# A change to a kernel

A Trainium2 kernel in Tile. Each change is traced through the code before it is run; then its result is given, and at the end why.

## The inputs

From the reference program:

~~~python
D_MODEL = 2048
BATCH = 1
SEQ = 256
DEPTH = 1
PLE_DIM = 256
N_HEADS = 16
HEAD_DIM = 128
D_ATTN = N_HEADS * HEAD_DIM
D_RNN = ((4 * D_MODEL // 3 + 255) // 256) * 256
N_RNN_BLOCKS = 16
RNN_BLOCK = D_RNN // N_RNN_BLOCKS
CONV_WIDTH = 4
LRU_C = 8.0
D_FF = ((8 * D_MODEL + 3 * 256 - 1) // (3 * 256)) * 256
Q_BLOCK = 128
EPS = 1e-6
IN_WIDTHS = (D_RNN, D_RNN, D_ATTN, D_ATTN, D_ATTN, D_MODEL, D_MODEL)
D_IN = sum(IN_WIDTHS)
IN_SPLIT_POINTS = tuple(int(v) for v in np.cumsum(IN_WIDTHS)[:-1])
DEPTH_2 = 2
D_MIX = D_MODEL
A_HEADS = 4
A_HEAD_DIM = 128
A_QK_HALF = A_HEAD_DIM // 2
D_A = A_HEADS * A_HEAD_DIM
B_HEADS = 8
B_HEAD_DIM = 128
D_B = B_HEADS * B_HEAD_DIM
DILATED_PATTERNS = ((128, 1), (512, 4), (2048, 16))
D_C = D_MIX - D_A - D_B
CONV_WIDTH_2 = 31
BLOCK = 128
N_BUCKETS = 32
MAX_DISTANCE = 2048
N_ATTN_HEADS = A_HEADS + B_HEADS
ALPHA = (2 * DEPTH_2) ** 0.25
BETA = (8 * DEPTH_2) ** -0.25
EPS_2 = 1e-5
D_IN_2 = sum(IN_SIZES)
def setup_inputs(seed=0):
    out = dict(first_inputs(seed))
    for name, value in second_inputs(seed + 1).items():
        if name != "x":
            out[name + "_2"] = value
    return out
def setup_inputs(seed=0):
    import zlib
    import numpy as np
    out = dict(_drawn_inputs(seed))
    spreads = {}
    factors = {'g_mix': 5.259,
     'b_rg_a': 8.0,
     'b_rg_x': 8.0,
     'q_gain': 8.0,
     'k_gain': 8.0,
     'g_ffn': 4.262,
     'g_ple': 27.907,
     'diff_lambda_2': 6.755,
     'diff_head_gain_2': 43.367,
     'conv_b_2': 8.0,
     'conv_ln_g_2': 41.856,
     'conv_ln_b_2': 38.124}
    for name, (base, spread) in spreads.items():
        noise = np.random.default_rng([zlib.crc32(name.encode()), seed]).standard_normal(out[name].shape)
        drawn = base * np.exp(spread * noise) if base else spread * noise
        out[name] = __import__('jax').numpy.asarray(drawn.astype(out[name].dtype))
    for name, factor in factors.items():
        out[name] = (out[name] * factor).astype(out[name].dtype)
    return out
~~~

## The kernel

This version passes the check below. Parts that the changes do not touch are left out, as marked.

~~~python
import math
from collections import deque
from contextlib import ExitStack
import numpy as np
import concourse.bass as bass
from concourse import mybir
from concourse._compat import with_exitstack
F32 = mybir.dt.float32
F32R = mybir.dt.float32r
AF = mybir.ActivationFunctionType
OP = mybir.AluOpType
AX = mybir.AxisListType
T = 256
D = 2048
KD = D // 128
D_RNN = 2816
KR = D_RNN // 128
RNN_BLOCK = 176
H1 = 16
D_FF = 5632
KF = D_FF // 128
EPS = 1e-6
EPS_2 = 1e-5
LRU_C = 8.0
DEPTH_2 = 2
A_H, B_H = 4, 8
TAPS = 31
ALPHA = (2 * DEPTH_2) ** 0.25
N_BUCKETS = 32
MAX_DISTANCE = 2048
NEG = -1e30
G = 8
LA = 3
N_CHUNKS = 7852
NT = -(-N_CHUNKS // G)
COL_XR, COL_GR, COL_Q, COL_K, COL_V, COL_GA, COL_GB = 0, 22, 44, 60, 76, 92, 108
C2_AQ, C2_AK, C2_AV, C2_AG = 0, 4, 8, 12
C2_BQ, C2_BK, C2_BV, C2_BG = 16, 24, 32, 40
C2_CU, C2_CGLU, C2_CG = 48, 52, 56
VW = 512
VEC = {}
def _vec_layout():
    at = 0
    for name, n in (
        ("g_mix", KD), ("conv_w", 4 * KR), ("conv_b", KR), ("b_rg_a", KR), ("b_rg_x", KR),
        ("lru_lambda", KR), ("q_gain", 1), ("k_gain", 1), ("g_ffn", KD), ("g_ple", KD),
        ("head_gain0", 1), ("head_gain1", 1), ("dw0", 4 * TAPS), ("dw1", 4 * TAPS),
        ("cb0", 4), ("cb1", 4), ("clg0", 4), ("clg1", 4), ("clb0", 4), ("clb1", 4),
        ("ln0", 2 * KD), ("ln1", 2 * KD), ("lam0", 256), ("lam1", 256),
    ):
        VEC[name] = (at, n)
        at += n
    return at
NV = _vec_layout()
def rg_span(m):
    lo = (m * 128) // RNN_BLOCK * RNN_BLOCK
    hi = min(((m * 128 + 127) // RNN_BLOCK + 1) * RNN_BLOCK, D_RNN)
    return range(lo // 128, (hi - 1) // 128 + 1)
@with_exitstack
def hybrid_kernel(ctx, tc, wst, xin, pin, vec, cst, relb, onehot, out, order):
    nc = tc.nc
    V, S, PE = nc.vector, nc.scalar, nc.tensor
    fix = ctx.enter_context(tc.tile_pool(name="fix", bufs=1))
    pool = ctx.enter_context(tc.tile_pool(name="pool", bufs=1))
    wp = ctx.enter_context(tc.tile_pool(name="wp", bufs=1))
    ps = ctx.enter_context(tc.tile_pool(name="ps", bufs=1, space=bass.MemoryType.PSUM))
    dram = ctx.enter_context(tc.tile_pool(name="dram", bufs=1, space=bass.MemoryType.DRAM))
    ctx.enter_context(tc.manual_schedule(engines={mybir.EngineType.PE}))
    SETS = {AF.Ln: "natural_log_exp_and_others", AF.Exp: "natural_log_exp_and_others",
            AF.Sigmoid: "sigmoid_and_others", AF.Tanh: "sigmoid_and_others",
            AF.Silu: "silu_and_others", AF.Sqrt: "sqrt_and_others",
            AF.Gelu_apprx_tanh: "gelu_apprx_tanh_and_others"}
    epoch = {"set": None, "ins": []}
    after = mybir.DependencyInfo(mybir.DependencyClass.NoSync, mybir.DependencyReason.DATA)
    def act(o, i, func, **kw):
        if func not in SETS:
            return S.activation(o, i, func, **kw)
        if SETS[func] != epoch["set"]:
            p = S.preload_act_table_set(SETS[func]).ins
            for q in epoch["ins"]:
                tc.add_manual_dep(p, q.name, after, reason="table order")
            epoch["set"], epoch["ins"] = SETS[func], [p]
        r = S.activation(o, i, func, **kw)
        tc.add_manual_dep(r.ins, epoch["ins"][0].name, after, reason="table order")
        epoch["ins"].append(r.ins)
        return r
    uid = [0]
    def nm(s):
        uid[0] += 1
        return f"{s}_{uid[0]}"
    def ct(dt=F32, cols=256):
        return pool.tile([128, cols], dt, name=nm("c"), tag="c", bufs=107)
    def wt(cols=384):
        return pool.tile([128, cols], F32, name=nm("w"), tag="w", bufs=11)
    def st(cols=2):
        return pool.tile([128, cols], F32, name=nm("s"), tag="s", bufs=24)
    def pm(cols=256):
        return ps.tile([128, cols], F32, name=nm("pm"), tag="mm", bufs=4)
    def pa(cols=512):
        return ps.tile([128, cols], F32, name=nm("pa"), tag="at", bufs=2)
    def pst(cols=512):
        return ps.tile([128, cols], F32, name=nm("pst"), tag="st", bufs=2)
    x = fix.tile([128, KD, T], F32, name="x")
    sv = fix.tile([128, NV], F32, name="sv")
    cs = fix.tile([128, 640], F32, name="cs")
    gm = fix.tile([128, KD], F32, name="gm")
# ... lines 107 to 110 left out
    onesD = fix.tile([128, 128], F32, name="onesD")
    ones5 = fix.tile([128, 128], F32, name="ones5")
    ones1 = fix.tile([128, 128], F32, name="ones1")
    negones = fix.tile([128, 128], F32, name="negones")
    e6 = fix.tile([128, 1], F32, name="e6")
    e5 = fix.tile([128, 1], F32, name="e5")
    one = fix.tile([128, 1], F32, name="one")
# ... lines 118 to 121 left out
    def vcol(name, j=0):
        at, n = VEC[name]
        assert j < n
        return sv[:, at + j:at + j + 1]
    hi_t, lo_t = {}, {}
    state = {"prep": LA + 1}
    def prep(t):
        raw = wp.tile([128, G * 128], F32, name=nm("raw"), tag="raw", bufs=LA + 2)
        nc.sync.dma_start(raw, wst[t])
        h = wp.tile([128, G * 128], F32R, name=nm("whi"), tag="whi", bufs=LA + 1)
        lo = wp.tile([128, G * 128], F32R, name=nm("wlo"), tag="wlo", bufs=LA + 1)
        n = 2 if t == 0 else 1
        for j in range(n):
            s = slice(j * G * 128 // n, (j + 1) * G * 128 // n)
            with tc.high_priority():
                act(h[:, s], raw[:, s], AF.Copy)
                V.tensor_tensor(lo[:, s], raw[:, s], h[:, s].bitcast(F32), op=OP.subtract)
        hi_t[t], lo_t[t] = h, lo
    def wnext(key, kr, mc, n=1):
        i = len(order)
        t, c = divmod(i, G)
        assert c + n <= G
        while state["prep"] <= min(t + LA, NT - 1):
            prep(state["prep"])
            state["prep"] += 1
        for j in range(n):
            order.append((key, kr, mc + j))
        for old in [o for o in hi_t if o < t]:
            del hi_t[old], lo_t[old]
        s = slice(c * 128, (c + n) * 128)
        return hi_t[t][:, s], lo_t[t][:, s]
    def mm3(o, w, a, first, last):
        wh, wl = w
        ah, al = a
        PE.matmul(o, wh, ah, start=first, stop=False)
        PE.matmul(o, wh, al, start=False, stop=False)
        PE.matmul(o, wl, ah, start=False, stop=last)
    sides = deque()
    def nothing():
        pass
    def side(n=1):
        for _ in range(n):
            if sides:
                sides.popleft()()
    def flush():
        while sides:
            sides.popleft()()
    def proj(key, mc, ops, krs=None, cols=256):
        o = pm(cols)
        krs = list(krs if krs is not None else range(len(ops)))
        for j, (kr, a) in enumerate(zip(krs, ops)):
            mm3(o, wnext(key, kr, mc), a, j == 0, j == len(ops) - 1)
        return o
    def proj4(keys, ops, cols=256, hooks={}):
        os = [pm(cols) for _ in keys]
        for kr, a in enumerate(ops):
            if kr in hooks:
                hooks[kr]()
            for o, (key, mc) in zip(os, keys):
                mm3(o, wnext(key, kr, mc), a, kr == 0, kr == len(ops) - 1)
        return os
    def vproj(key, mc, ops, scale_cols, sides_between=True):
        os = [pm(512) for _ in range(2)]
        for kr, (ah, al) in enumerate(ops):
            wh, wl = wnext(key, kr, mc, 4)
            first, last = kr == 0, kr == len(ops) - 1
            for b, o in enumerate(os):
                tb = slice(b * 128, (b + 1) * 128)
                PE.matmul(o, ah[:, tb], wh, start=first, stop=False)
                PE.matmul(o, ah[:, tb], wl, start=False, stop=False)
                PE.matmul(o, al[:, tb], wh, start=False, stop=last)
            if sides_between and kr % 4 == 3:
                side()
        v = []
        for b, o in enumerate(os):
            row = []
            for j in range(2):
                t = ct()
                src = o[:, j * 256:(j + 1) * 256]
                if scale_cols is None:
                    act(t, src, AF.Copy)
                else:
                    act(t, src, AF.Copy, scale=scale_cols[:, b:b + 1])
                row += [t[:, 0:128], t[:, 128:256]]
            v.append(row)
        return v
    def split(src):
        h, lo = ct(F32R), ct(F32R)
        act(h, src, AF.Copy)
        V.tensor_tensor(lo, src, h.bitcast(F32), op=OP.subtract)
        return h, lo
    def split_g(src, gcol):
        h, lo = ct(F32R), ct(F32R)
        act(h, src, AF.Copy, scale=gcol)
        V.scalar_tensor_tensor(lo, src, gcol, h.bitcast(F32), op0=OP.mult, op1=OP.subtract)
        return h, lo
    def rsqrt(ms, eps, mk):
        y0, s = mk(), mk()
        act(y0, ms, AF.Ln, bias=eps_t[eps])
        act(y0, y0, AF.Exp, scale=-0.5)
        epoch["ins"].append(act(s, y0, AF.Square).ins)
        V.scalar_tensor_tensor(s, ms, eps, s, op0=OP.add, op1=OP.mult)
        V.tensor_scalar(s, s, -0.5, 1.5, op0=OP.mult, op1=OP.add)
        V.tensor_tensor(y0, y0, s, op=OP.mult)
        return y0
    def add_sq(acc, src, first, E=V):
        if first:
            return act(acc, src, AF.Square)
        t = ct()
        r = act(t, src, AF.Square)
        E.tensor_tensor(acc, acc, t, op=OP.add)
        return r
    def rms_scale(acc):
        p = pst()
        PE.matmul(p[:, :256], onesD, acc, start=True, stop=True)
        return rsqrt(p[:, :256], EPS, ct)
    for t in range(KD // 2):
        if t <= LA:
            prep(t)
        nc.sync.dma_start(x[:, 2 * t:2 * t + 2], xin[:, 2 * t:2 * t + 2])
    ops, acc = [], ct()
    for k in range(KD):
        h, lo = ct(F32R), ct(F32R)
        V.tensor_scalar(h, x[:, k], gm[:, k:k + 1], None, op0=OP.mult)
        behind = V.scalar_tensor_tensor(lo, x[:, k], gm[:, k:k + 1], h.bitcast(F32), op0=OP.mult, op1=OP.subtract)
        ops.append((h, lo))
        with tc.high_priority():
            behind_s = add_sq(acc, x[:, k], k == 0, nc.gpsimd)
    rr = {}
    def late_loads():
        nc.sync.dma_start(sv, vec)
        nc.sync.dma_start(cs, cst[:, :640])
    def token_scale():
        rr["R"] = rms_scale(acc)
        pc = pst()
        for b in range(2):
            PE.matmul(pc[:, 2 * b:2 * b + 2], acc[:, b * 128:(b + 1) * 128], onesD[:, 0:2], start=True, stop=True)
        rr["Rc"] = rsqrt(pc[:, 0:4:2], EPS, st)
    first4 = proj4([("w_in", COL_XR), ("w_in", COL_GR), ("w_in", COL_XR + 1), ("w_in", COL_GR + 1)], ops,
                   hooks={3: late_loads, 13: token_scale})
    R, Rc = rr["R"], rr["Rc"]
    sp = pool.tile([128, KR], F32, name="sp")
    cneg = pool.tile([128, KR], F32, name="cneg")
    cpos = pool.tile([128, KR], F32, name="cpos")
# ... lines 266 to 270 left out
    qscale = pool.tile([128, 1], F32, name="qscale")
# ... lines 272 to 276 left out
    V.tensor_tensor(sp, sp, cpos, op=OP.add)
    V.tensor_scalar(cneg, sp, -LRU_C, None, op0=OP.mult)
    V.tensor_scalar(cpos, sp, LRU_C, None, op0=OP.mult)
    nlams, gcols = [], []
    for layer in range(DEPTH_2):
        lam_init = 0.8 - 0.6 * math.exp(-0.3 * layer)
        nlam, gcol = fix.tile([128, 1], F32, name=f"nlam{layer}"), fix.tile([128, 1], F32, name=f"gcol{layer}")
# ... lines 284 to 289 left out
        V.tensor_tensor(nlam, ls[:, 1:2], ls[:, 0:1], op=OP.subtract)
        V.tensor_scalar(nlam, nlam, -lam_init, None, op0=OP.add)
        V.tensor_scalar(gcol, vcol(f"head_gain{layer}"), 1.0 - lam_init, None, op0=OP.mult)
        nlams.append(nlam)
        gcols.append(gcol)
    stack.close()
    xc, xcs, gr, rt, it, yr = {}, {}, {}, {}, {}, {}
    def xr_job(m):
        o = first4[2 * m] if m < 2 else proj("w_in", COL_XR + m, ops)
        pad = wt(259)
        V.memset(pad[:, 0:3], 0.0)
        with tc.high_priority():
            V.tensor_tensor(pad[:, 3:259], o, R, op=OP.mult)
        c = ct()
        V.tensor_scalar(c, pad[:, 0:256], vcol("conv_w", m), vcol("conv_b", m), op0=OP.mult, op1=OP.add)
        for k in range(1, 4):
            V.scalar_tensor_tensor(c, pad[:, k:k + 256], vcol("conv_w", k * KR + m), c, op0=OP.mult, op1=OP.add)
        xc[m], xcs[m] = c, split(c)
    def gr_job(m):
        o = first4[2 * m + 1] if m < 2 else proj("w_in", COL_GR + m, ops)
        gr[m] = ct()
        with tc.high_priority():
            V.tensor_tensor(gr[m], o, R, op=OP.mult)
    def rg_job(m):
        span = rg_span(m)
        for key, d, b in (("rg_a", rt, "b_rg_a"), ("rg_x", it, "b_rg_x")):
            o = proj(key, m, [xcs[k] for k in span], span)
            d[m] = ct()
            with tc.high_priority():
                act(d[m], o, AF.Copy)
        for k in [k for k in xcs if all(k not in rg_span(mm) for mm in range(m + 1, KR))]:
            del xcs[k]
    at = {}
    def lru(ms):
        tt = {}
        def sig(ms):
            for m in ms:
                act(rt[m], rt[m], AF.Sigmoid, bias=vcol("b_rg_a", m))
                act(it[m], it[m], AF.Sigmoid, bias=vcol("b_rg_x", m))
        def tanh():
            for m in ms:
                tt[m] = ct()
                act(tt[m], rt[m], AF.Tanh, scale=cpos[:, m:m + 1])
                V.tensor_tensor(it[m], it[m], xc.pop(m), op=OP.mult)
        def decay():
            for m in ms:
                act(rt[m], rt[m], AF.Exp, scale=cneg[:, m:m + 1])
                s = ct()
                act(s, rt[m], AF.Square)
                V.scalar_tensor_tensor(tt[m], s, 1.0, tt[m], op0=OP.add, op1=OP.mult)
        def gelu():
            for m in ms:
                act(gr[m], gr[m], AF.Gelu_apprx_tanh)
        def root():
            for m in ms:
                act(tt[m], tt[m], AF.Sqrt)
                V.tensor_tensor(it[m], it[m], tt[m], op=OP.mult)
        def scan(ms):
            for m in ms:
                V.tensor_tensor_scan(tt[m], rt[m], it[m], initial=0.0, op0=OP.mult, op1=OP.add)
                V.tensor_tensor(gr[m], gr[m], tt[m], op=OP.mult)
                yr[m] = split(gr[m])
                del gr[m], rt[m], it[m], tt[m]
        h = (len(ms) + 1) // 2
        sides.extend([lambda: sig(ms[:h]), lambda: sig(ms[h:]), tanh, decay, gelu, root,
                      lambda: scan(ms[:h]), lambda: scan(ms[h:])])
    ready, batch = 0, []
    for m in range(KR):
# ... lines 358 to 361 left out
        while ready < KR and rg_span(ready)[-1] <= m - (m < KR - 1):
            rg_job(ready)
            side()
            batch.append(ready)
            ready += 1
            if len(batch) == 4 or ready == KR:
                lru(tuple(batch))
                batch = []
    assert ready == KR
    gates = {}
    def gate_job(m, col):
        o = proj("w_in", col + m, ops)
        t = ct()
        with tc.high_priority():
            V.tensor_tensor(t, o, R, op=OP.mult)
        gates[m] = t
    for m in range(KD):
        gate_job(m, COL_GA)
        side()
    flush()
    for m in range(KD):
        act(gates[m], gates[m], AF.Sigmoid)
    yrl = [yr.pop(m) for m in range(KR)]
    for m in range(KD):
        o = proj("w_rnn_out", m, yrl)
        V.tensor_tensor(gates[m], o, gates[m], op=OP.mult)
    mixr = dict(gates)
    gates.clear()
    del yrl
    def head_norm(src, gcol):
        s = ct()
        act(s, src, AF.Square)
        p = pst()
        PE.matmul(p[:, :256], ones1, s, start=True, stop=True)
        return p
    def head_job(col, gcol):
        o = proj("w_in", col, ops)
        q = ct()
        with tc.high_priority():
            V.tensor_tensor(q, o, R, op=OP.mult)
        s = ct()
        act(s, q, AF.Square)
        def fin():
            p = pst()
            PE.matmul(p[:, :256], ones1, s, start=True, stop=True)
            r = rsqrt(p[:, :256], EPS, ct)
            V.scalar_tensor_tensor(q, q, gcol, r, op0=OP.mult, op1=OP.mult)
        return q, fin
    yo = {}
    def stick_stages(h, q, k, v0, v1):
        d = {}
        def s1():
            p = pa()
            PE.matmul(p[:, 0:256], k[:, 0:128], q, start=True, stop=True)
            PE.matmul(p[:, 256:384], k[:, 128:256], q[:, 128:256], start=True, stop=True)
            z, t = wt(), wt()
            V.tensor_tensor(z, p[:, :384], maskneg, op=OP.add)
            act(t, z, AF.Abs)
            act(t, t, AF.Exp, scale=-1.0)
            act(t, t, AF.Ln, bias=one)
            V.scalar_tensor_tensor(t, z, 0.0, t, op0=OP.max, op1=OP.add)
            d["z"], d["t"] = z, t
        def s2():
            p = pa()
            t, z = d["t"], d["z"]
            PE.matmul(p[:, 0:256], negtri, t[:, 0:256], start=True, stop=False)
            PE.matmul(p[:, 128:256], negones, t[:, 256:384], start=False, stop=True)
            PE.matmul(p[:, 256:384], negtri, t[:, 256:384], start=True, stop=True)
            V.tensor_tensor(z, p[:, :384], z, op=OP.add)
            act(z, z, AF.Exp)
        def s3():
            p = pa()
            w = d["z"]
            PE.matmul(p[:, 0:256], v0, w[:, 0:256], start=True, stop=False)
            PE.matmul(p[:, 128:256], v1, w[:, 256:384], start=False, stop=True)
            yo[h] = split(p[:, 0:256])
            d.clear()
        return s1, s2, s3
    def interleave(stages):
        n = len(stages)
        k = len(stages[0])
        def step(i):
            for j in range(k - 1, -1, -1):
                if 0 <= i - 2 * j < n:
                    stages[i - 2 * j][j]()
        return [lambda i=i: step(i) for i in range(n + 2 * (k - 1))]
    for g in range(4):
        qs, ks = [], []
        late = []
        for lst, col, gc in ((qs, COL_Q, qscale), (ks, COL_K, vcol("k_gain"))):
            for j in range(4):
                q, fin = head_job(col + 4 * g + j, gc)
                lst.append(q)
                side()
                late.append(fin)
                if len(late) > 1:
                    late.pop(0)()
        v = vproj("w_in", COL_V + 4 * g, ops, Rc)
        late.pop(0)()
        flush()
        sides.extend(interleave([stick_stages(4 * g + j, qs[j], ks[j], v[0][j], v[1][j]) for j in range(4)]))
    del qs, ks, v, q, fin
    for m in range(KD):
        gate_job(m, COL_GB)
        side()
    flush()
    for m in range(KD):
        act(gates[m], gates[m], AF.Sigmoid)
    del ops
    yol = [yo.pop(h) for h in range(H1)]
    mix = []
    for m in range(KD):
        o = proj("w_attn_out", m, yol)
        V.tensor_tensor(gates[m], o, gates[m], op=OP.mult)
        V.tensor_tensor(gates[m], gates[m], mixr[m], op=OP.add)
        mix.append(split(gates[m]))
    gates.clear()
    mixr.clear()
    del yol
    ops = []
    acc = ct()
    for m in range(KD):
        o = proj("w_o", m, mix)
        V.tensor_tensor(x[:, m], o, x[:, m], op=OP.add)
        ops.append(split_g(x[:, m], vcol("g_ffn", m)))
        add_sq(acc, x[:, m], m == 0)
    del mix
    R = None
    bias = {}
    scratch = dram.tile([A_H + B_H, 128, 384], F32, name="scratch")
    rel_sb = pool.tile([N_BUCKETS, A_H + B_H], F32, name="rel_sb")
    nc.gpsimd.dma_start(rel_sb, relb)
    bt = {}
    def bias_load():
        oh = pool.tile([N_BUCKETS, 384], F32, name="oh", tag="w", bufs=11)
        nc.gpsimd.dma_start(oh, onehot)
        la, lb = wt(), wt()
        nc.gpsimd.dma_start(la, cst[:, 640:1024])
        nc.gpsimd.dma_start(lb, cst[:, 1024:1408])
        bt.update(oh=oh, la=la, lb=lb)
    def bias_rows(h):
        bt[h] = pool.tile([N_BUCKETS, 128], F32, name=nm("rb"), tag="c", bufs=107)
        V.tensor_copy(bt[h], rel_sb[:, h:h + 1].to_broadcast([N_BUCKETS, 128]))
    def bias_head(h):
        p = pa()
        PE.matmul(p[:, :384], bt.pop(h), bt["oh"], start=True, stop=True)
        r = wt()
        V.tensor_tensor(r, p[:, :384], bt["la" if h < A_H else "lb"], op=OP.add)
        nc.gpsimd.dma_start(scratch[h], r)
        bias[h] = ct()
        sc = scratch[h]
        nc.gpsimd.dma_start(bias[h], bass.AP(tensor=sc.tensor, offset=sc.offset + 127, ap=[[383, 128], [1, 256]]))
    sides.append(bias_load)
    sides.append(lambda: bias_rows(0))
    for h in range(A_H + B_H):
        sides.append(lambda h=h: (bias_rows(h + 1) if h + 1 < A_H + B_H else None, bias_head(h)))
    half = KF // 2
    for hf in range(2):
        hid = []
        for f in range(half):
            m = hf * half + f
            og = proj("w_ffn_gu", m, ops)
            ou = proj("w_ffn_gu", KF + m, ops) if R is None else None
            R = R if ou is None else rms_scale(acc)
            s = ct()
# ... lines 527 to 530 left out
            V.tensor_tensor(s, ou, s, op=OP.mult)
            hid.append(split(s))
        if hf:
            ops2, acc = [], ct()
            del ops
            psplit = []
            for k in range(2):
                t = ct()
                nc.gpsimd.dma_start(t, pin[:, k])
                psplit.append(split(t))
        for m in range(KD):
            o = proj("w_ffn_down", m, hid, range(hf * half, (hf + 1) * half))
            t = ct()
            V.tensor_tensor(t, o, R, op=OP.mult)
            V.tensor_tensor(x[:, m], x[:, m], t, op=OP.add)
            if hf:
                ops2.append(split_g(x[:, m], vcol("g_ple", m)))
                add_sq(acc, x[:, m], m == 0)
        del hid
    flush()
    bt.clear()
    ops = ops2
    del ops2
    pp = []
    for m in range(KD):
        o = proj("w_ple_proj", m, psplit)
        t = ct()
        act(t, o, AF.Copy)
        pp.append(t)
    R = rms_scale(acc)
    nops = []
    for m in range(KD):
        o = proj("w_ple_gate", m, ops)
        t = ct()
        V.tensor_tensor(t, o, R, op=OP.mult)
        act(t, t, AF.Sigmoid)
        V.tensor_tensor(t, t, pp[m], op=OP.mult)
        V.tensor_tensor(x[:, m], x[:, m], t, op=OP.add)
        nops.append(split(x[:, m]))
    ops = nops
    del nops, pp, psplit
    def softmax(p, h, scale):
        s = wt()
        b = bias[h]
        V.scalar_tensor_tensor(s[:, 0:256], p[:, 0:256], scale, b, op0=OP.mult, op1=OP.add)
        V.scalar_tensor_tensor(s[:, 256:384], p[:, 256:384], scale, b[:, 128:256], op0=OP.mult, op1=OP.add)
        mx, l = st(), st()
        V.reduce_max(mx[:, 0:1], s[:, 0:256], axis=AX.X)
        V.reduce_max(mx[:, 1:2], s[:, 256:384], axis=AX.X)
        V.tensor_scalar(mx, mx, -1.0, None, op0=OP.mult)
        act(s[:, 0:256], s[:, 0:256], AF.Exp, bias=mx[:, 0:1], accum_out=l[:, 0:1])
        act(s[:, 256:384], s[:, 256:384], AF.Exp, bias=mx[:, 1:2], accum_out=l[:, 1:2])
        V.reciprocal(l, l)
        return s, l
    def scale_rows(s, l):
        V.tensor_scalar(s[:, 0:256], s[:, 0:256], l[:, 0:1], None, op0=OP.mult)
        V.tensor_scalar(s[:, 256:384], s[:, 256:384], l[:, 1:2], None, op0=OP.mult)
    def scores(q, k, lo, hi):
        p = pa()
        PE.matmul(p[:, 0:256], q[lo:hi, 128:256], k[lo:hi, :], start=True, stop=True)
        PE.matmul(p[:, 256:384], q[lo:hi, 0:128], k[lo:hi, 0:128], start=True, stop=True)
        return p
    def transposed(s):
        p = pa()
        PE.transpose(p[:, 0:128], s[:, 256:384], ident)
        PE.transpose(p[:, 128:256], s[:, 0:128], ident)
        PE.transpose(p[:, 256:384], s[:, 128:256], ident)
        w = wt()
        act(w, p[:, :384], AF.Copy)
        return w
    def weighted(w, v0, v1):
        p = pa()
        PE.matmul(p[:, 0:256], v0, w[:, 0:256], start=True, stop=False)
        PE.matmul(p[:, 128:256], v1, w[:, 256:384], start=False, stop=True)
        return p[:, 0:256]
    def dil_stages(h, q, k, v0, v1, res):
        d = {}
        def s1():
            d["s"], l = softmax(scores(q, k, 0, 128), A_H + h, 128.0 ** -0.5)
            scale_rows(d["s"], l)
        def s2():
            d["w"] = transposed(d.pop("s"))
        def s3():
            o = weighted(d.pop("w"), v0, v1)
            t = ct()
            V.tensor_copy(t, o)
            res[h] = t
        return s1, s2, s3
    def diff_stages(h, q, k, v0, v1, nlam, gcol, res):
        d = {}
        def s1():
            d["a"], l = softmax(scores(q, k, 0, 64), h, 64.0 ** -0.5)
            scale_rows(d["a"], l)
        def s1b():
            s, l = softmax(scores(q, k, 64, 128), h, 64.0 ** -0.5)
            a = d["a"]
            V.tensor_tensor(l, l, nlam.to_broadcast([128, 2]), op=OP.mult)
            V.scalar_tensor_tensor(a[:, 0:256], s[:, 0:256], l[:, 0:1], a[:, 0:256], op0=OP.mult, op1=OP.add)
            V.scalar_tensor_tensor(a[:, 256:384], s[:, 256:384], l[:, 1:2], a[:, 256:384], op0=OP.mult, op1=OP.add)
        def s2():
            d["w"] = transposed(d.pop("a"))
        def s3():
            o = weighted(d.pop("w"), v0, v1)
            t, s = ct(), ct()
            act(t, o, AF.Copy)
            act(s, o, AF.Square)
            d["t"], d["s"] = t, s
        def s4():
            t = d.pop("t")
            p = pst()
            PE.matmul(p[:, :256], ones1, d.pop("s"), start=True, stop=True)
            r = rsqrt(p[:, :256], EPS_2, ct)
            V.scalar_tensor_tensor(t, t, gcol, r, op0=OP.mult, op1=OP.mult)
            res[h] = t
        return s1, s1b, s2, s3, s4
    for layer in range(DEPTH_2):
        W = f"w_in_2_{layer}"
# ... lines 648 to 650 left out
        dq = deque()
        def folded(o):
            wgb = st()
            t = ct()
            with tc.high_priority():
                V.tensor_copy(wgb, o[:, 256:258])
                V.tensor_scalar(wgb[:, 0:1], wgb[:, 0:1], -1.0, None, op0=OP.mult)
                V.scalar_tensor_tensor(t, ln["mean"], wgb[:, 0:1], o[:, 0:256], op0=OP.mult, op1=OP.add)
            V.tensor_tensor(t, t, ln["r"], op=OP.mult)
            return t, wgb[:, 1:2]
        def glu(c, u, g):
            s = ct()
            act(s, g[0], AF.Sigmoid, **({} if g[1] is None else {"bias": g[1]}))
            pad = wt(286)
            V.memset(pad[:, 0:30], 0.0)
            if u[1] is None:
                V.tensor_tensor(pad[:, 30:286], u[0], s, op=OP.mult)
            else:
                V.scalar_tensor_tensor(pad[:, 30:286], u[0], u[1], s, op0=OP.add, op1=OP.mult)
            hp.append(pad)
            a = ct()
            cacc.append(a)
            def tap(k):
                wcol = vcol(f"dw{layer}", 4 * k + c)
                if k == 0:
                    V.tensor_scalar(a, pad[:, 0:256], wcol, vcol(f"cb{layer}", c), op0=OP.mult, op1=OP.add)
                else:
                    V.scalar_tensor_tensor(a, pad[:, k:k + 256], wcol, a, op0=OP.mult, op1=OP.add)
            for k in range(TAPS):
                dq.append(lambda k=k: tap(k))
        def bg(n):
            for _ in range(n):
                if dq:
                    dq.popleft()()
        if layer:
            o4 = proj4([(W, C2_CU), (W, C2_CGLU), (W, C2_CU + 1), (W, C2_CGLU + 1)], dgs, 258, {2: stats})
            o4 = [folded(o) for o in o4]
            ops = []
            for c in range(4):
                if c > 1:
                    o4 += [folded(proj(W, col + c, dgs, cols=258)) for col in (C2_CU, C2_CGLU)]
                glu(c, o4[2 * c], o4[2 * c + 1])
                for m in range(4 * c, 4 * c + 4):
                    normed(m, nc.gpsimd if m % 2 else V)
                    ops.append(split(x[:, m]))
            del dgs, o4
        else:
            for c in range(4):
                glu(c, (proj(W, C2_CU + c, ops), None), (proj(W, C2_CGLU + c, ops), None))
        def plain(col):
            o = proj(W, col, ops)
            t = ct()
            with tc.high_priority():
                act(t, o, AF.Copy)
            return t
        aq, ak = [], []
        for lst, col in ((aq, C2_AQ), (ak, C2_AK)):
            for j in range(A_H):
                lst.append(plain(col + j))
                bg(4)
        av = vproj(W, C2_AV, ops, None)
        bg(16)
        res_a, res_b = {}, {}
        sides.extend(interleave([diff_stages(h, aq[h], ak[h], av[0][h], av[1][h], nlam, gcol, res_a) for h in range(A_H)]))
        del aq, ak, av
        cn = {}
        def conv_sum():
            s = ct()
            V.tensor_tensor(s, cacc[0], cacc[1], op=OP.add)
            V.tensor_tensor(s, s, cacc[2], op=OP.add)
            V.tensor_tensor(s, s, cacc[3], op=OP.add)
            cn["s"] = s
        def conv_center():
            p = pst()
            PE.matmul(p[:, :256], ones5, cn.pop("s"), start=True, stop=True)
            for c in range(4):
                V.tensor_tensor(cacc[c], cacc[c], p[:, :256], op=OP.subtract)
            q = ct()
            for c in range(4):
                add_sq(q, cacc[c], c == 0)
            cn["q"] = q
        def conv_norm():
            p = pst()
            PE.matmul(p[:, :256], ones5, cn.pop("q"), start=True, stop=True)
            r = rsqrt(p[:, :256], EPS_2, ct)
            for c in range(4):
                V.tensor_tensor(cacc[c], cacc[c], r, op=OP.mult)
        for g in range(2):
            bq, bk = [], []
            for lst, col in ((bq, C2_BQ), (bk, C2_BK)):
                for j in range(4):
                    lst.append(plain(col + 4 * g + j))
                    bg(5 if g == 0 else 4)
                    side()
            bv = vproj(W, C2_BV + 4 * g, ops, None)
            bg(16)
            assert not sides
            seq = interleave([dil_stages(4 * g + j, bq[j], bk[j], bv[0][j], bv[1][j], res_b) for j in range(4)])
            if g == 1:
                assert not dq
                hp.clear()
                conv_sum()
                seq.insert(3, conv_center)
                seq.insert(6, conv_norm)
            sides.extend(seq)
            del bq, bk, bv
        pre = {}
        for c in range(4):
            for name, col in (("cg", C2_CG), ("ag", C2_AG), ("bg", C2_BG)):
                pre[name, c] = plain(col + c)
                side()
        assert not sides
        flush()
        yops, sc = [], []
        def gated(key, kr, value):
            t = pre.pop(key)
            act(t, t, AF.Silu)
            V.tensor_tensor(t, value, t, op=OP.mult)
            yops.append((kr, split(t)))
        for h in range(4, B_H):
            o = proj(W, C2_BG + h, ops)
            if h == 4:
                for c in range(4):
                    act(cacc[c], cacc[c], AF.Silu, bias=vcol(f"clb{layer}", c), scale=vcol(f"clg{layer}", c))
                    sc.append(split(cacc[c]))
                late = []
            t = ct()
            act(t, o, AF.Silu)
            V.tensor_tensor(t, res_b.pop(h), t, op=OP.mult)
            late.append((4 + h, split(t)))
            gated(("ag", h - 4), h - 4, res_a.pop(h - 4))
            gated(("bg", h - 4), h, res_b.pop(h - 4))
        for c in range(4):
            gated(("cg", c), 12 + c, proj(f"conv_pw_2_{layer}", c, sc))
        yops += late
        del sc, late, t
        cacc.clear()
        del ops
        last = layer == DEPTH_2 - 1
        lnat = VEC[f"ln{layer}"][0]
        accd, accq = ct(), ct()
        shift = ct()
        krs = [kr for kr, _ in yops]
        yo2 = [a for _, a in yops]
        dgs = []
        def centred(m):
            if m == 0:
                V.tensor_copy(accd, x[:, 0])
                act(accq, x[:, 0], AF.Square)
            elif m < KD - 1:
                V.tensor_tensor(accd, accd, x[:, m], op=OP.add)
                add_sq(accq, x[:, m], False)
            if not last:
                h, lo = ct(F32R, 258), ct(F32R, 258)
                gb = sv[:, lnat + 2 * m:lnat + 2 * m + 2]
                act(h[:, 0:256], x[:, m], AF.Copy, scale=gb[:, 0:1])
                V.tensor_copy(h[:, 256:258], gb)
                V.scalar_tensor_tensor(lo[:, 0:256], x[:, m], gb[:, 0:1], h[:, 0:256].bitcast(F32),
                                       op0=OP.mult, op1=OP.subtract)
                V.tensor_tensor(lo[:, 256:258], gb, h[:, 256:258].bitcast(F32), op=OP.subtract)
                dgs.append((h, lo))
        for m in range(KD):
            o = proj(f"w_out_2_{layer}", m, yo2, krs)
            if m == 0:
                V.scalar_tensor_tensor(x[:, 0], x[:, 0], ALPHA, o, op0=OP.mult, op1=OP.add)
                continue
            if m == 1:
                p = pst()
                PE.matmul(p[:, :256], ones1, x[:, 0], start=True, stop=True)
                act(shift, p[:, :256], AF.Copy)
                V.tensor_tensor(x[:, 0], x[:, 0], shift, op=OP.subtract)
                centred(0)
# ... lines 823 to 829 left out
        ln = {}
        def stats():
            pd, pq = pst(), pst()
            PE.matmul(pd[:, 0:256], onesD, accd, start=True, stop=False)
            PE.matmul(pq[:, 0:256], onesD, accq, start=True, stop=False)
            PE.matmul(pd[:, 0:256], onesD, x[:, KD - 1], start=False, stop=True)
            PE.matmul(pq[:, 0:256], onesD, sq, start=False, stop=True)
            var, mean = ct(), ct()
            act(var, pd[:, 0:256], AF.Square)
            act(mean, pd[:, 0:256], AF.Copy)
            V.tensor_tensor(var, pq[:, 0:256], var, op=OP.subtract)
            ln["mean"], ln["r"] = mean, rsqrt(var, EPS_2, ct)
        def normed(m, E=V, E2=V):
            E.tensor_tensor(x[:, m], x[:, m], ln["mean"], op=OP.subtract)
            E2.tensor_tensor(x[:, m], x[:, m], ln["r"], op=OP.mult)
            act(x[:, m], x[:, m], AF.Identity, bias=sv[:, lnat + 2 * m + 1:lnat + 2 * m + 2],
                scale=sv[:, lnat + 2 * m:lnat + 2 * m + 1])
        if last:
            stats()
            for m in range(KD):
                E = nc.gpsimd if m % 4 == 3 else V
# ... lines 851 to 853 left out
def _bucket(d):
    d = np.maximum(d, 0)
    exact = N_BUCKETS // 2
    df = np.maximum(d, 1).astype(np.float64)
    large = exact + (np.log(df / exact) / math.log(MAX_DISTANCE / exact) * (N_BUCKETS - exact)).astype(np.int64)
    return np.where(d < exact, d, np.minimum(large, N_BUCKETS - 1))
# ... lines 860 to 875 left out
    def put(name, z):
        at, n = VEC[name]
        v[:, at:at + n] = np.asarray(z).reshape(n, 128).T
# ... lines 879 to 887 left out
        at, n = VEC[f"lam{i}"]
# ... lines 889 to 897 left out
    for key, name in (("rg_a", "w_rg_a"), ("rg_x", "w_rg_x")):
# ... lines 899 to 904 left out
    for i, (key, kr, mc) in enumerate(order):
        w[i // G, :, i % G] = mats[key][kr * 128:(kr + 1) * 128, mc * 128:(mc + 1) * 128]
    return w.reshape(NT, 128, G * 128)
def kernel(**inputs):
# ... lines 909 to 913 left out
    def ein(name, shape):
        return nc.dram_tensor(name, shape, F32, kind="ExternalInput").ap()
# ... lines 916 to 918 left out
    out = nc.dram_tensor("out_dram", (128, KD, T), F32, kind="ExternalOutput").ap()
# ... lines 920 to 937 left out
~~~

## The check

Each version is built for the chip and then run in the instruction-level simulator with its race detector on. The run must end, and the outputs must be finite and agree with the reference within bounds. A version can fail by a data race, a semaphore race, a deadlock, NaN or inf, wrong values, a read of memory that it has not written, or a refusal by the build. The simulator fills memory that was never written with NaN and refuses most reads of bytes that still belong to an earlier tile. Tile gives a tile its slot at its first write; tiles of one tag take their slots in the order in which the code first writes them, while other ready work may be reordered; a deadlock over slots is found when the kernel is built. The race detector takes semaphore waits and drains, with what follows from them, as order. Queue order serves between TensorE's matmuls and transposes, except in the row-tile case below; on another engine it does not order a compute instruction's write after an earlier compute instruction's read, whatever the distance. It also counts as data races, when nothing orders them, two engines on one PSUM bank and 32-partition quadrant, reads included; two matmuls from different row tiles of one tiling mode into one bank and quadrant; and two Pool instructions in which different Q7 cores both read or both write the same 16 partitions, the cores being counted from each operand's start partition. A wait on an engine's compute instruction covers its earlier compute instructions. Most reads of SBUF or PSUM bytes last written under another tensor's name are refused, padding included.

## Change 1, to the kernel above

~~~diff
--- before.py
+++ after.py
@@ -33,6 +33,7 @@
 LA = 3
 N_CHUNKS = 7852
 NT = -(-N_CHUNKS // G)
+NC, NP = 37, 37
 COL_XR, COL_GR, COL_Q, COL_K, COL_V, COL_GA, COL_GB = 0, 22, 44, 60, 76, 92, 108
 C2_AQ, C2_AK, C2_AV, C2_AG = 0, 4, 8, 12
 C2_BQ, C2_BK, C2_BV, C2_BG = 16, 24, 32, 40
@@ -88,8 +89,13 @@
     def nm(s):
         uid[0] += 1
         return f"{s}_{uid[0]}"
-    def ct(dt=F32, cols=256):
-        return pool.tile([128, cols], dt, name=nm("c"), tag="c", bufs=107)
+    def ct(cols=256):
+        return pool.tile([128, cols], F32, name=nm("c"), tag="c", bufs=NC)
+    def pair():
+        return pool.tile([128, 516], F32R, name=nm("p"), tag="p", bufs=NP)
+    def pair_ct():
+        t = pool.tile([128, 516], F32, name=nm("p"), tag="p", bufs=NP)
+        return t[:, 0:256], t[:, 256:512]
     def wt(cols=384):
         return pool.tile([128, cols], F32, name=nm("w"), tag="w", bufs=11)
     def st(cols=2):
@@ -152,10 +158,19 @@
         return hi_t[t][:, s], lo_t[t][:, s]
     def mm3(o, w, a, first, last):
         wh, wl = w
-        ah, al = a
-        PE.matmul(o, wh, ah, start=first, stop=False)
-        PE.matmul(o, wh, al, start=False, stop=False)
-        PE.matmul(o, wl, ah, start=False, stop=last)
+        PE.matmul(o[:, 0:512], wh, a[:, 0:512], start=first, stop=False)
+        PE.matmul(o[:, 0:256], wl, a[:, 0:256], start=False, stop=last)
+    def mm3_gb(o, w, a, first, last):
+        wh, wl = w
+        PE.matmul(o, wh, a[:, 0:258], start=first, stop=False)
+        PE.matmul(o, wh, a[:, 258:516], start=False, stop=False)
+        PE.matmul(o, wl, a[:, 0:258], start=False, stop=last)
+    def total(o):
+        t = ct()
+        with tc.high_priority():
+            act(t, o[:, 256:512], AF.Copy)
+            V.tensor_tensor(t, t, o[:, 0:256], op=OP.add)
+        return t
     sides = deque()
     def nothing():
         pass
@@ -166,30 +181,30 @@
     def flush():
         while sides:
             sides.popleft()()
-    def proj(key, mc, ops, krs=None, cols=256):
-        o = pm(cols)
+    def proj(key, mc, ops, krs=None, gb=False):
+        o = pm(258 if gb else 512)
         krs = list(krs if krs is not None else range(len(ops)))
         for j, (kr, a) in enumerate(zip(krs, ops)):
-            mm3(o, wnext(key, kr, mc), a, j == 0, j == len(ops) - 1)
-        return o
-    def proj4(keys, ops, cols=256, hooks={}):
-        os = [pm(cols) for _ in keys]
+            (mm3_gb if gb else mm3)(o, wnext(key, kr, mc), a, j == 0, j == len(ops) - 1)
+        return o if gb else total(o)
+    def proj4(keys, ops, gb=False, hooks={}):
+        os = [pm(258 if gb else 512) for _ in keys]
         for kr, a in enumerate(ops):
             if kr in hooks:
                 hooks[kr]()
             for o, (key, mc) in zip(os, keys):
-                mm3(o, wnext(key, kr, mc), a, kr == 0, kr == len(ops) - 1)
-        return os
+                (mm3_gb if gb else mm3)(o, wnext(key, kr, mc), a, kr == 0, kr == len(ops) - 1)
+        return os if gb else [total(o) for o in os]
     def vproj(key, mc, ops, scale_cols, sides_between=True):
         os = [pm(512) for _ in range(2)]
-        for kr, (ah, al) in enumerate(ops):
+        for kr, a in enumerate(ops):
             wh, wl = wnext(key, kr, mc, 4)
             first, last = kr == 0, kr == len(ops) - 1
             for b, o in enumerate(os):
                 tb = slice(b * 128, (b + 1) * 128)
-                PE.matmul(o, ah[:, tb], wh, start=first, stop=False)
-                PE.matmul(o, ah[:, tb], wl, start=False, stop=False)
-                PE.matmul(o, al[:, tb], wh, start=False, stop=last)
+                PE.matmul(o, a[:, tb], wh, start=first, stop=False)
+                PE.matmul(o, a[:, tb], wl, start=False, stop=False)
+                PE.matmul(o, a[:, 256 + b * 128:384 + b * 128], wh, start=False, stop=last)
             if sides_between and kr % 4 == 3:
                 side()
         v = []
@@ -206,15 +221,17 @@
             v.append(row)
         return v
     def split(src):
-        h, lo = ct(F32R), ct(F32R)
+        a = pair()
+        h, lo = a[:, 0:256], a[:, 256:512]
         act(h, src, AF.Copy)
         V.tensor_tensor(lo, src, h.bitcast(F32), op=OP.subtract)
-        return h, lo
+        return a
     def split_g(src, gcol):
-        h, lo = ct(F32R), ct(F32R)
+        a = pair()
+        h, lo = a[:, 0:256], a[:, 256:512]
         act(h, src, AF.Copy, scale=gcol)
         V.scalar_tensor_tensor(lo, src, gcol, h.bitcast(F32), op0=OP.mult, op1=OP.subtract)
-        return h, lo
+        return a
     def rsqrt(ms, eps, mk):
         y0, s = mk(), mk()
         act(y0, ms, AF.Ln, bias=eps_t[eps])
@@ -241,10 +258,11 @@
         nc.sync.dma_start(x[:, 2 * t:2 * t + 2], xin[:, 2 * t:2 * t + 2])
     ops, acc = [], ct()
     for k in range(KD):
-        h, lo = ct(F32R), ct(F32R)
+        a = pair()
+        h, lo = a[:, 0:256], a[:, 256:512]
         V.tensor_scalar(h, x[:, k], gm[:, k:k + 1], None, op0=OP.mult)
         behind = V.scalar_tensor_tensor(lo, x[:, k], gm[:, k:k + 1], h.bitcast(F32), op0=OP.mult, op1=OP.subtract)
-        ops.append((h, lo))
+        ops.append(a)
         with tc.high_priority():
             behind_s = add_sq(acc, x[:, k], k == 0, nc.gpsimd)
     rr = {}
@@ -313,10 +331,7 @@
     def rg_job(m):
         span = rg_span(m)
         for key, d, b in (("rg_a", rt, "b_rg_a"), ("rg_x", it, "b_rg_x")):
-            o = proj(key, m, [xcs[k] for k in span], span)
-            d[m] = ct()
-            with tc.high_priority():
-                act(d[m], o, AF.Copy)
+            d[m] = proj(key, m, [xcs[k] for k in span], span)
         for k in [k for k in xcs if all(k not in rg_span(mm) for mm in range(m + 1, KR))]:
             del xcs[k]
     at = {}
@@ -500,7 +515,7 @@
         nc.gpsimd.dma_start(lb, cst[:, 1024:1408])
         bt.update(oh=oh, la=la, lb=lb)
     def bias_rows(h):
-        bt[h] = pool.tile([N_BUCKETS, 128], F32, name=nm("rb"), tag="c", bufs=107)
+        bt[h] = pool.tile([N_BUCKETS, 128], F32, name=nm("rb"), tag="c", bufs=NC)
         V.tensor_copy(bt[h], rel_sb[:, h:h + 1].to_broadcast([N_BUCKETS, 128]))
     def bias_head(h):
         p = pa()
@@ -553,10 +568,7 @@
     del ops2
     pp = []
     for m in range(KD):
-        o = proj("w_ple_proj", m, psplit)
-        t = ct()
-        act(t, o, AF.Copy)
-        pp.append(t)
+        pp.append(proj("w_ple_proj", m, psplit))
     R = rms_scale(acc)
     nops = []
     for m in range(KD):
@@ -683,12 +695,12 @@
                 if dq:
                     dq.popleft()()
         if layer:
-            o4 = proj4([(W, C2_CU), (W, C2_CGLU), (W, C2_CU + 1), (W, C2_CGLU + 1)], dgs, 258, {2: stats})
+            o4 = proj4([(W, C2_CU), (W, C2_CGLU), (W, C2_CU + 1), (W, C2_CGLU + 1)], dgs, True, {2: stats})
             o4 = [folded(o) for o in o4]
             ops = []
             for c in range(4):
                 if c > 1:
-                    o4 += [folded(proj(W, col + c, dgs, cols=258)) for col in (C2_CU, C2_CGLU)]
+                    o4 += [folded(proj(W, col + c, dgs, gb=True)) for col in (C2_CU, C2_CGLU)]
                 glu(c, o4[2 * c], o4[2 * c + 1])
                 for m in range(4 * c, 4 * c + 4):
                     normed(m, nc.gpsimd if m % 2 else V)
@@ -698,11 +710,7 @@
             for c in range(4):
                 glu(c, (proj(W, C2_CU + c, ops), None), (proj(W, C2_CGLU + c, ops), None))
         def plain(col):
-            o = proj(W, col, ops)
-            t = ct()
-            with tc.high_priority():
-                act(t, o, AF.Copy)
-            return t
+            return proj(W, col, ops)
         aq, ak = [], []
         for lst, col in ((aq, C2_AQ), (ak, C2_AK)):
             for j in range(A_H):
@@ -801,14 +809,15 @@
                 V.tensor_tensor(accd, accd, x[:, m], op=OP.add)
                 add_sq(accq, x[:, m], False)
             if not last:
-                h, lo = ct(F32R, 258), ct(F32R, 258)
+                a = pair()
+                h, lo = a[:, 0:258], a[:, 258:516]
                 gb = sv[:, lnat + 2 * m:lnat + 2 * m + 2]
                 act(h[:, 0:256], x[:, m], AF.Copy, scale=gb[:, 0:1])
                 V.tensor_copy(h[:, 256:258], gb)
                 V.scalar_tensor_tensor(lo[:, 0:256], x[:, m], gb[:, 0:1], h[:, 0:256].bitcast(F32),
                                        op0=OP.mult, op1=OP.subtract)
                 V.tensor_tensor(lo[:, 256:258], gb, h[:, 256:258].bitcast(F32), op=OP.subtract)
-                dgs.append((h, lo))
+                dgs.append(a)
         for m in range(KD):
             o = proj(f"w_out_2_{layer}", m, yo2, krs)
             if m == 0:
~~~

### Trace

1. The diff, hunk by hunk.
 - Constants: `NC, NP = 37, 37`.
 - Allocators: tag "c" goes from 107 slots to 37, F32 only. `pair()` adds tag "p", 37 slots of [128, 516] F32R. `pair_ct` adds an F32 form of "p".
 - `mm3` takes one pair: 512 columns with `wh`, then 256 with `wl`. `mm3_gb` keeps three matmuls of 258. `total` adds the two halves into a "c" tile.
 - `proj`, `proj4`: PSUM tiles of 512 or 258 columns under tag "mm", result through `total` unless `gb`.
 - `vproj`: slices of the pair replace `ah`, `al`.
 - `split`, `split_g` and the first `ops` loop write pairs.
 - `rg_job`, the `pp` loop and `plain`: the copy out of PSUM is dropped, since `proj` returns SBUF.
 - `bias_rows`: bufs=NC for the tag "c" tile.
 - Layer 1: `gb=True` in place of `cols=258`.
 - `centred`: halves 0:258 and 258:516 of a pair.

2. PSUM sizes. `pm(512)` is 512 × 4 = 2048 B, one bank. Tags: mm 4, at 2, st 2, so 8 banks, as many as before. The Trainium skill (PSUM) limits one matmul output to one 2 KiB bank, and 512 fp32 fits exactly.

3. Accumulation. Does the narrower matmul spoil the right half? For kr = 0, `start=first` on `o[:, 0:512]` clears the bank's bits and overwrites 512 columns. Then `wl` with `start=False` adds to columns 0:256 only. For kr = 1 the 512-wide matmul adds everywhere. Left is wh·h + wl·h, right is wh·lo. `total` copies the right half, then adds the left: the same three products as before. The right half's last matmul carries `stop=False`; that page measures `last_mm` as having no effect, so the sum stands on hardware. How the builder treats it is not shown.

4. `total`'s operands. `V.tensor_tensor(t, t, o[:, 0:256])` has one PSUM input, which is allowed. ScalarE and VectorE read the same bank, but Tile serialises two engines on one bank of a tensor. The second instruction also reads `t`, so it follows the first. No race.

5. `vproj` indices. For b = 0, `a[:, 0:128]` and `a[:, 256:384]`; for b = 1, `a[:, 128:256]` and `a[:, 384:512]`. These are h and lo token blocks. Closed.

6. `mm3_gb`. Pairs from `centred` write 0:256, 256:258, 258:514 and 514:516, all 516 columns. Reads are 0:258 and 258:516. Ordinary pairs never write 512:516, and `mm3` stops at 512. No unwritten byte is read.

7. Dropped copies. `rt[m]` and `it[m]` are now fresh "c" tiles from `total`; `lru` rewrites them in place. `glu` in layer 0 reads SBUF tiles. `first4` now holds four SBUF tiles. All are legal.

8. Space. Old "c" slots at up to 258 × 4 = 1032 B, padded to 1056: 107 × 1056 = 112992 B. New: 37 × 1024 + 37 × 2080 = 37888 + 76960 = 114848 B, growth 1856 B. Others in bytes: x 16384, sv (1076 columns) about 4320, cs 2560, raw 20480, whi and wlo 32768, w 16896, s 768, four ones tiles 2048, small tiles about 670. That is near 96900, in all about 211750 against about 212,800 (about 208 KiB). What `stack` holds is in left-out lines, so this total is tight but not decided.

9. Slots of "p", which were formerly shared with everything in "c". How many pairs are live together? Loop at the start: KD = 16 pairs in `ops`. They are read by every `w_in` projection until the COL_GB gate jobs; `del ops` comes only after those. So 16 slots stay held through the recurrent branch.

10. Recurrent branch. `xc[m], xcs[m] = c, split(c)` takes one pair per m, 22 in all, each freed after the last `rg_job` whose span includes it. `yr[m] = split(gr[m])` takes one pair per m in `scan`, also 22 (KR = 2816 / 128). These stay until `yrl = [yr.pop(m) for m in range(KR)]` feeds `proj("w_rnn_out", m, yrl)`.

11. Is any `yr` pair freed before the last is written? The m = 0 projection of `w_rnn_out` reads kr = 0 to 21, and the projection m = 15 reads all 22 again. Each `yr` pair therefore has a reader after the writes of all 22. None can be released first.

12. Count at the last `scan`. `flush()` runs all sides before `w_rnn_out`. Even with all 22 `xcs` pairs released, live pairs are 16 (`ops`) + 21 (`yr` 0 to 20) = 37: every slot. `yr[21]` is the 38th, and its first write (`act(h, src, AF.Copy)` in `split`) needs a slot.

13. What could free one? An `ops` pair: its last readers are the Q, K, V and COL_GB projections on TensorE, coded after `w_rnn_out`. TensorE is in `manual_schedule(engines={mybir.EngineType.PE})`, so its matmuls keep code order, and `w_rnn_out` m = 0, kr = 21 comes first. That matmul reads `yr[21]`. A `yr` pair: its last reader is the m = 15 projection, also behind that matmul. The cycle is: slot for `yr[21]`, later matmul, matmul on `yr[21]`, slot.

14. Could the old pool hold this? Old: `ops` 32 + `yr` 44 + `gates` 16 = 92 single tiles, below 107 with work tiles besides. So the count agrees with the passing constant, and the split of one pool into 37 and 37 is what loses the spare: "c" has room then, but it cannot serve a pair.

15. A second place, the FFN first half: `hid` gets half = 44 / 2 = 22 pairs while `ops` (16) is still read by the second half's `w_ffn_gu`. Again 38 against 37, and `w_ffn_down` m = 0 reads all 22. The second half adds `ops2` (16) and `psplit` (2) beside `hid` (22): 40. The attention output needs `yol` 16 + `mix` 16 = 32, which fits.

16. Weighing. Arithmetic, indices and PSUM use hold. The slot cycle of steps 12 and 13 does not depend on scheduling: 38 simultaneous pairs are required, 37 exist. Such a cycle is found at build. A space refusal could precede it only if left-out lines take more than about 1 KiB, which the printed lines do not show. Forecast: deadlock over tag "p" at `yr[21]`.

Verdict before the run: it deadlocks (chance of passing: 3 in 100).

### Result

The version deadlocked.

~~~text
DeadlockException: Deadlock detected!
Tile p_825_4326 (needed by I-4327, InstActivation from kernel.py::78) is waiting for a slot of tag 'p' of pool 'pool' (bufs=37); all of that tag's slots are held by p_14_125, p_15_129, p_17_135, p_19_141, p_21_147, p_23_153, p_25_159, p_270_1408, p_271_1413, p_27_165, p_281_1468, p_282_1473, p_29_171, p_31_177, p_33_183, p_35_189, p_37_195, p_383_1985, p_384_1990, p_396_2054, p_397_2059, p_39_201, p_41_207, p_43_213, p_506_2644, p_507_2649, p_515_2684, p_516_2689, p_626_3264, p_627_3269, p_635_3304, p_636_3309, p_735_3823, p_736_3828, p_746_3883, p_747_3888, p_815_4271.
Tile whi_857_4528 (needed by I-4530, InstActivation from kernel.py::78) is waiting for a slot of tag 'whi' of pool 'wp' (bufs=4); all of that tag's slots are held by whi_840_4412, whi_846_4457, whi_849_4479, whi_852_4501.
Tile raw_875_4646 (needed by I-4647, InstDMACopy from kernel.py::136) is waiting for a slot of tag 'raw' of pool 'wp' (bufs=5); all of that tag's slots are held by raw_856_4526, raw_859_4548, raw_864_4575, raw_867_4597, raw_870_4619.
If the tiles on a line above must be live at the same time, raise bufs= for their tag or give some of them another tag.
  line 930, in kernel: with _tile.TileContext(nc) as tc:
~~~

## Trying a fix

Steps 12 and 13 found it: `p_825_4326` is the pair of `yr[21]`, and the 37 holders are 16 `ops` and 21 `yr` pairs. `whi_857_4528` and `raw_875_4646` queue behind it. Step 15's first FFN half also needs 38.

~~~diff
--- before.py
+++ after.py
@@ -34,5 +34,5 @@
 N_CHUNKS = 7852
 NT = -(-N_CHUNKS // G)
-NC, NP = 37, 37
+NC, NP = 33, 38
 COL_XR, COL_GR, COL_Q, COL_K, COL_V, COL_GA, COL_GB = 0, 22, 44, 60, 76, 92, 108
 C2_AQ, C2_AK, C2_AV, C2_AG = 0, 4, 8, 12
@@ -387,8 +387,7 @@
     def gate_job(m, col):
         o = proj("w_in", col + m, ops)
-        t = ct()
         with tc.high_priority():
-            V.tensor_tensor(t, o, R, op=OP.mult)
-        gates[m] = t
+            V.tensor_tensor(o, o, R, op=OP.mult)
+        gates[m] = o
     for m in range(KD):
         gate_job(m, COL_GA)
@@ -625,7 +624,7 @@
         def s3():
             o = weighted(d.pop("w"), v0, v1)
-            t = ct()
-            V.tensor_copy(t, o)
-            res[h] = t
+            if h % 2 == 0:
+                res[h], res[h + 1] = pair_ct()
+            V.tensor_copy(res[h], o)
         return s1, s2, s3
     def diff_stages(h, q, k, v0, v1, nlam, gcol, res):
@@ -644,5 +643,7 @@
         def s3():
             o = weighted(d.pop("w"), v0, v1)
-            t, s = ct(), ct()
+            if h % 2 == 0:
+                res[h], res[h + 1] = pair_ct()
+            t, s = res[h], ct()
             act(t, o, AF.Copy)
             act(s, o, AF.Square)
~~~

Thirty-eight pairs close both cycles. 33 × 1024 + 38 × 2080 = 112832 B stays below the original 112992 B. `pair_ct` moves attention results into spare pairs, where at most 35 are live. Tag "c" then peaks at 33, in the second gates and `w_attn_out`; the in-place gate removes a 34th. The second FFN half can delay `ops2`, but its last projection frees `hid`. The risk is the exact count of 33 and left-out lines. Chance of passing: 76 in 100.

The patched version passed the check.

The run confirms that 38 pair slots and 33 "c" slots fit and that the values hold; the patched version was not run on a chip. The patch cures the fault for the check. It gives up four "c" slots and puts the attention results in pairs. The in-place gate and the two `pair_ct` hunks were not tested alone, so no run shows that any one of them is needed. The peak of 33 is a hand count.

## Why change 1 failed

The rule comes from the description of the check: a tile takes its slot at its first write, and a deadlock over slots is found when the kernel is built. When a matmul must wait for the last-written tile of a set, TensorE is in `manual_schedule` so that its matmuls keep code order, and every tile of the set is read by that matmul or by a later one, the tag needs as many slots as the set has tiles. Before the change, the `ops` and `yr` halves and 16 `gates` drew on one "c" tag of 107 slots: 32 + 44 + 16 = 92, which left 15 for work tiles.

On a chip. The build stops while the instructions are being ordered, so no program exists and nothing reaches a chip.

The trace in hindsight. The forecast was right, and steps 12 and 13 decided it.

Step 15 is false in two counts. For its "40": `ops2[15]` is written only after the m = 15 projection has read all of `hid`, so at most 22 + 2 + 15 = 39 pairs are live together. Even that is not forced, since no `w_ffn_down` matmul waits for an `ops2` pair, and the patched version passes with 38 slots. For its "`yol` 16 + `mix` 16 = 32": `mix[15]` likewise follows the last read of `yol`, so at most 31 are live. Its 38 for the first half holds.

The space doubt of step 8 is settled for 37 and 37: a space refusal would have preceded the deadlock. The patched version's "c" and "p" take 33792 + 79040 = 112832 bytes, 2016 fewer than 114848, so its build does not test that total.

To carry over. When one pool tag is split into two by tile kind, count for each new tag the tiles that must be live at the same time, including those with later readers, because a spare slot in one tag cannot serve the other.
